# A change to a kernel

A Trainium2 kernel in Tile. Each change is traced through the code before it is run; then its result is given, and at the end why.

## The inputs

From the reference program:

~~~python
D_MODEL = 1024
BATCH = 1
SEQ = 256
DEPTH = 2
GRID_W = 64
CTX_LEN = 256
RET_HEADS = 4
RET_HD = 128
RET_W = RET_HEADS * RET_HD
RET_CHUNK = 128
RET_GN_EPS = 1e-5
NA_HEADS = 8
NA_HD = 64
NA_W = NA_HEADS * NA_HD
NA_KR_MAX = 8
NA_KC = 16
MIX_W = RET_W + NA_W
IN_W = 4 * RET_W + 3 * NA_W
RWKV_HD = 64
RWKV_HEADS = D_MODEL // RWKV_HD
DECAY_LORA = 64
AAA_LORA = 64
GATE_LORA = 160
RWKV_GN_EPS = 64e-5
FFN_HIDDEN = 2816
N_EXPERTS = 8
TOP_K = 2
EXPERT_HIDDEN = 3584
N_EVEN = (DEPTH + 1) // 2
N_ODD = DEPTH // 2
ROPE_BASE = 10000.0
NORM_EPS = 1e-6
F32 = jnp.float32
kernel_name = 'hybrid_retention_natten_rwkv7_moe_dit'
~~~

The reference program's inputs, by name, type and shape:

~~~text
x: float32 [1, 256, 1024]
c: float32 [1, 1024]
ctx: float32 [1, 256, 1024]
c_ctx: float32 [1024]
ada_w: float32 [2, 1024, 6144]
ada_b: float32 [2, 6144]
norm_mix_w: float32 [2, 1024]
norm_ffn_w: float32 [2, 1024]
ev_w_in: float32 [1, 1024, 3584]
ev_ret_decay_f: float32 [1, 4]
ev_ret_decay_b: float32 [1, 4]
ev_ret_gn_w: float32 [1, 512]
ev_na_qn_w: float32 [1, 64]
ev_na_kn_w: float32 [1, 64]
ev_na_rpb: float32 [1, 8, 15, 31]
ev_w_out: float32 [1, 1024, 1024]
ev_ffn_w13: float32 [1, 1024, 5632]
ev_ffn_w2: float32 [1, 2816, 1024]
od_mu: float32 [1, 6, 1024]
od_w_rkv: float32 [1, 3, 1024, 1024]
od_w0: float32 [1, 2, 1024]
od_w1: float32 [1, 2, 1024, 64]
od_w2: float32 [1, 2, 64, 1024]
od_a0: float32 [1, 2, 1024]
od_a1: float32 [1, 2, 1024, 64]
od_a2: float32 [1, 2, 64, 1024]
od_g1: float32 [1, 1024, 160]
od_g2: float32 [1, 160, 1024]
od_k_k: float32 [1, 1024]
od_k_a: float32 [1, 1024]
od_r_k: float32 [1, 1024]
od_ln_w: float32 [1, 1024]
od_ln_b: float32 [1, 1024]
od_w_o: float32 [1, 1024, 1024]
od_router: float32 [1, 1024, 8]
od_moe_w13: float32 [1, 8, 1024, 7168]
od_moe_w2: float32 [1, 8, 3584, 1024]
~~~

## The kernel

This version passes the check below. Parts that the changes do not touch are left out, as marked.

~~~python
from contextlib import ExitStack
import concourse.bass as bass
import concourse.tile as tile
from concourse import mybir
from concourse._compat import with_exitstack
F32 = mybir.dt.float32
F32R = mybir.dt.float32r
BF16 = mybir.dt.bfloat16
I32 = mybir.dt.int32
AF = mybir.ActivationFunctionType
ALU = mybir.AluOpType
AX = mybir.AxisListType
PSUM = bass.MemoryType.PSUM
D = 1024
KC = 8
ADA_PE = (4, 5, 6)
NTOK = 512
LAT = 256
FFC = 22
NE = 8
EH = 3584
# ... lines 22 to 28 stand in the diff
VOFF, NV = {}, 0
for _n, _w in _VCOLS:
    VOFF[_n] = NV
    NV += _w
_CCOLS = [("ident", 128), ("blkones", 128), ("iota", 128), ("tri", 128), ("mask", 256), ("reset", 512),
          ("tokcol", 8)]
COFF, NC_A = {}, 0
# ... lines 36 to 43 left out
class Plan:
    def __init__(self, bufs):
        self.bufs, self.units, self.count = bufs, [], {}
        self.written, self.readers, self.users = {}, {}, {}
    def new(self, tag):
        n = self.count[tag] = self.count.get(tag, -1) + 1
        return tag, n
    def add(self, eng, cost, fn, r=(), w=(), mb=0, after=()):
# ... lines 52 to 62 left out
        for x in (*r, *w):
            if x[0] in self.bufs:
                assert self.count[x[0]] - x[1] < self.bufs[x[0]], x
                old = x[1] - self.bufs[x[0]]
                while old >= 0 and (x[0], old) not in self.users:
# ... lines 68 to 70 left out
        self.units.append((eng, cost, fn, deps - {i, None}, mb))
    def run(self):
        units = self.units
        n = len(units)
        after = [[] for _ in range(n)]
        for i, x in enumerate(units):
            for j in x[3]:
                after[j].append(i)
# ... lines 79 to 85 left out
        at, start, on = [0.0] * n, [0.0] * n, [None] * n
# ... lines 87 to 99 left out
        for _ in range(n):
# ... lines 101 to 135 left out
def body(ctx: ExitStack, tc: tile.TileContext, A, out, dbg=None):
    nc = tc.nc
    V, S, G, T = nc.vector, nc.scalar, nc.gpsimd, nc.tensor
    cp = ctx.enter_context(tc.tile_pool(name="cp", bufs=1))
# ... lines 140 to 145 left out
    ps = ctx.enter_context(tc.tile_pool(name="ps", bufs=8, space=PSUM))
    def bank(name="bank"):
        return ps.tile([128, 512], F32, tag="bank", name=name)
# ... lines 149 to 170 left out
    ident = ccol("ident")
# ... lines 172 to 181 left out
    xs = [cp.tile([128, KC, LAT], F32, name="xl"), cp.tile([128, KC, LAT], F32, name="xc")]
    def load_raw(ap, n=2048):
        raw = wq.get("rp", wq["p"]).tile([128, 2048], F32, tag="raw", name="raw", bufs=wq["raw"])
        nc.sync.dma_start(raw[:, :n], ap)
        return raw
    def split(src, shape, tag, eng=None, bufs=None, pool=None, n=None):
# ... lines 188 to 196 left out
        T.matmul(dst, ah, bh, start=start, stop=False)
        T.matmul(dst, ah, bl, start=False, stop=False)
        T.matmul(dst, al, bh, start=False, stop=stop)
# ... lines 200 to 207 left out
    def ws_split(raw, j, kn=KC, eng=None):
# ... lines 209 to 244 left out
        raw = load_raw(A["ada"][l, b])
# ... lines 246 to 255 left out
        raw = load_raw(A["adac"][i]).rearrange("p (k m) -> p k m", k=KC)
# ... lines 257 to 279 left out
    def rms_rstd(pool, n, b=None):
# ... lines 281 to 284 left out
        rs = pool.tile([128, NTOK], F32, tag="rs", name="rs", bufs=1)
# ... lines 286 to 288 left out
    def norm_mod(pool, l, which, n, hf=None, ssq=None, lo_eng=None, each=None):
        rs = rms_rstd(pool, n, ssq)
# ... lines 291 to 296 left out
        for k in range(KC):
# ... lines 298 to 301 left out
            if hf is None:
                f = pool.tile([128, NTOK], F32, tag="tmp", name="nf", bufs=5)
                dst = [f[:, s * LAT:(s + 1) * LAT] for s in range(ns)]
            else:
                dst = hf(k)
# ... lines 307 to 328 left out
    with tc.tile_pool(name="st", bufs=1) as wq["rp"]:
# ... lines 330 to 342 left out
        raw = load_raw(A["w_rq"][0])
# ... lines 344 to 348 left out
    at = ExitStack()
# ... lines 350 to 387 left out
    def ev_nqk(which):
# ... lines 389 to 404 left out
        two = []
        return f
    def tm_linear(name, dst, between=None):
        banks = [bank("tm") for _ in range(4)]
        for kh in range(2):
# ... lines 410 to 445 left out
        S.activation(e1, dc[0], AF.Exp, scale=lg[:, h:h + 1])
        S.activation(e2, dc[1], AF.Exp, scale=lg[:, 4 + h:5 + h])
# ... lines 448 to 514 left out
        S.activation(f, yt, AF.Copy, scale=vcol("gnw", h))
    mf, live = {}, []
# ... lines 517 to 585 left out
    def residual(l, gate, n, ssq=None):
# ... lines 587 to 601 left out
    ws_linear(wblocks("w_outa", 0, 2), lambda k: mix[k], NTOK, residual(0, 2, NTOK), per_block=4, kn=4,
              between=att_tick)
# ... lines 604 to 614 left out
    for gi, gk in enumerate((8, 8, 6)):
        hid = []
# ... lines 617 to 639 left out
    NP, NG = 2, 4
# ... lines 641 to 672 left out
    def mixed(s, k, n, tag, bufs, pool, eng=None):
# ... lines 674 to 681 left out
    def k_outer(ap, s, nm, n):
        raw = load_raw(ap, nm * 1024)
        ws = [split(raw[:, j * 1024:(j + 1) * 1024].rearrange("p (k m) -> p k m", k=KC), [128, KC, 128], "w",
# ... lines 685 to 696 left out
    def ev_k(m, b):
# ... lines 698 to 702 left out
        S.activation(kr, b, AF.Copy, scale=vcol("k_k", m))
        S.activation(sq, kr, AF.Square)
        def rest():
            b2 = bank("kss")
            T.matmul(b2, blkones, sq, start=True, stop=True)
            V.tensor_scalar(sq, b2, 1e-24, None, op0=ALU.max)
            S.activation(sq, sq, AF.Ln, scale=65536.0)
            tc.keep_in_program_order(S.activation(sq, sq, AF.Exp, scale=-0.5, bias=eps6[:, 3:4]))
            V.scalar_tensor_tensor(kr, kr, -1.0, sq, op0=ALU.mult, op1=ALU.mult)
# ... lines 712 to 715 left out
    for b in range(2):
        raw = load_raw(A["wk"][b])
        ws4 += [ws_split(raw, j) for j in range(2)]
    kb = [bank("kb") for _ in range(4)]
    xk = []
    def k_chunk(k):
        x2 = xx[:, k].rearrange("p (s t) -> p s t", s=2)
        G.tensor_add(x2, hpad[:, k, :, 0:LAT], hpad[:, k, :, 2:LAT + 2])
        V.scalar_tensor_tensor(x2, x2, 0.5, hv[k], op0=ALU.mult, op1=ALU.subtract)
        xk.append(mixed(1, k, NTOK, "xa", 8, pp, eng=V))
# ... lines 726 to 730 left out
    late.extend([ev_later(m, kb[m]) for m in range(4)])
    ws_linear(wblocks("wk", 2, 4), lambda k: xk[k], NTOK, lambda m, b: ev_later(4 + m, b))
    b, = k_outer(A["lora1"][0], 3, 1, NTOK)
# ... lines 734 to 737 left out
    b, = k_outer(A["lora1"][1], 4, 1, NTOK)
    S.copy(lora[:, 1], b)
    nc.scalar.dma_start(dlora, lora)
    xr = [mixed(0, k, LAT, "xr", 8, hpp) for k in range(KC)]
    rts = [xs[1][:, p] for p in range(KC)]
    xv = []
    def next_xv():
        if len(xv) < KC:
            xv.append(mixed(2, len(xv), NTOK, "xa", 8, pp))
    ws_linear(wblocks("wr", 0, NG), lambda k: xr[k], LAT, lambda m, b: S.copy(rts[m], b[:, :LAT]) and None, between=next_xv)
    flush_late()
    bs = k_outer(A["g1"], 5, 2, LAT)
# ... lines 750 to 752 left out
    ph.close()
    wps.close()
    open_weights(2, 2, reuse_waits="tile")
    rw = ExitStack()
    rw.enter_context(tc.manual_schedule())
    gp_ = rw.enter_context(tc.tile_pool(name="gp", bufs=1, reuse_waits="tile"))
# ... lines 759 to 765 stand in the diff
    pieces = [(p, z) for p in range(KC) for z in range(2)]
    ch3 = lambda a: a.rearrange("p (c t) -> p c t", t=CH)
    og = xs[1]
    MAP = dict(lo=("rp", [128, 2, NTOK], 1), lo2=("rp", [128, 2, 128], 2), sa=("rp", [128, 2, NTOK], 2), Y=("rp", [128, 2, NTOK], 2), Lc=("rp", [128, NTOK], 2),
               X0=("rp", [128, NTOK], 2), PR=("rp", [128, LAT], 2), BK=("rp", [128, 8, 2, CH], 2),
               XR=("rp", [128, 1280], 3), bon=("rp", [128, LAT], 2), SK=("rp", [128, 4, 2, CH], 2),
               TK=("rp", [128, 8, 128], 1), vf=("rp", [128, 2, NP, 64], 2),
               Lt=("gp", [128, 8, NP, CH], 1), Ld=("gp", [128, 2, 8, NP, CH], 1), Lo=("gp", [128, 8, NP, 32], 2),
               un=("gp", [128, 32, 32], 1), um=("gp", [128, 32, 32], 1), ut=("gp", [128, 256], 1),
               wt=("gp", [128, 512], 1),
               UV=("bp", [128, 2, 4, 2, 128], 2), Sd=("bp", [128, NP * 64], 3), rec=("bp", [128, 2, W_LAT + 128], 3), X=("bp", [128, NP * 128], 2),
               ro=("ro", [128, 4, 512], 1), mu=("ro", [128, 3, 2, NP, 2], 1),
               lnt=("bp", [128, 2, NP, 2, 64], 1), vt=("bp", [128, 2, 2, NP, 64], 1),
               Yo=("ro", [128, 2, KC, 2, 64], 1),
# ... lines 780 to 786 stand in the diff
               bp3=("ps", [128, 512], 2), bg=("ps", [128, 512], 1), bxu=("ps", [128, 512], 2),
               bsn=("ps", [128, 512], 2), by=("ps", [128, 512], 1))
    pl_ = Plan({k: v[2] for k, v in MAP.items()})
    u, new = pl_.add, pl_.new
# ... lines 791 to 797 stand in the diff
        if k not in slots:
            pl = {"rp": rp, "gp": gp_, "wp": wq["p"], "ps": ps}.get(pool) or pools[pool]
            slots[k] = pl.tile(shape, F32R if b[0] in SPLIT else F32, tag="bank" if pool == "ps" else SAME.get(b[0], f"{b[0]}{k[1]}"),
                               name=f"{b[0]}{k[1]}", **({} if pool == "ps" else {"bufs": 1}))
        return slots[k]
    def values(g):
        raw = new("raw")
        u("SP", .1, lambda: nc.sync.dma_start(t(raw), A["wv"][g]), w=[raw], mb=1)
        wh, wl = [new("wh"), new("wh")], [new("wl"), new("wl")]
        for i in range(2):
            src = lambda i=i: t(raw)[:, i * 1024:(i + 1) * 1024].rearrange("p (k m) -> p k m", k=4)
            u("ACT", .95, lambda i=i, src=src: S.copy(t(wh[i]), src()), r=[raw], w=[wh[i]])
            u(either(1.1), 0, lambda e, i=i, src=src: VG[e].tensor_sub(t(wl[i]), src(), t(wh[i]).bitcast(F32)), r=[raw, wh[i]],
              w=[wl[i]])
        for t2 in range(2):
            b = new("bg")
            def unit(i, tt, t2=t2, b=b):
                o = (2 * t2 + tt) * 128
                for k in range(4):
                    mm3(t(b)[:, tt * 256:(tt + 1) * 256], xv[4 * i + k][0][:, o:o + 128], xv[4 * i + k][1][:, o:o + 128],
                        t(wh[i])[:, k], t(wl[i])[:, k], i == 0 and k == 0 and tt == 0, i == 1 and k == 3 and tt == 1)
            def out(tt, f, b=b):
                S.copy(t(f), t(b)[:, tt * 256:(tt + 1) * 256].rearrange("p (a h i) -> p h a i", h=2, a=NP))
            for i in range(2):
                for tt in range(2):
                    u("PE", 1.4, lambda i=i, tt=tt, f=unit: f(i, tt), r=[wh[i], wl[i], ("xv",)], w=[b])
# ... lines 824 to 831 left out
    def decays(i, d):
# ... lines 833 to 836 left out
        if z == 0:
            lo2s[p] = new("lo2")
            u("SP", .1, lambda lo2=lo2s[p]: nc.sync.dma_start(
                t(lo2), A["lora2"].rearrange("p (a d) -> p a d", a=2)[:, :, p * 128:(p + 1) * 128]), w=[lo2s[p]], mb=.13)
        lo2 = lo2s[p]
        for j in range(2):
# ... lines 843 to 845 left out
            u("ACT", .6, lambda j=j, b=b: S.activation(t(sa)[:, j], t(b), AF.Tanh, scale=.5,
                                                       bias=hb[:, j * 16 + z * 8 + p:j * 16 + z * 8 + p + 1]), w=[b, (*sa, j)])
        u({"ACT": .45, "POOL": 1.0}, 0, lambda e: (S.activation(t(sa)[:, 0], t(sa)[:, 0], AF.Copy, scale=.5, bias=.5) if e == "ACT" else
                   VG[e].tensor_scalar(t(sa)[:, 0], t(sa)[:, 0], .5, .5, op0=ALU.mult, op1=ALU.add)), w=[sg])
# ... lines 850 to 853 left out
        u("DVE", .62, lambda: V.tensor_tensor_scan(t(Lc), ccol("reset"), t(sa)[:, 0], 0.0, op0=ALU.mult, op1=ALU.add),
          r=[sg], w=[Lc])
        for j, x in enumerate((X0, al)):
            u("ACT", .6, lambda j=j, x=x: S.activation(t(X0) if j == 0 else t(sa)[:, 1], t(sa)[:, 1], AF.Identity,
                                                       scale=bka[:, j, p:p + 1], bias=bka[:, 2 + j, p:p + 1]),
# ... lines 859 to 897 left out
            u("DVE", .4, lambda: V.scalar_tensor_tensor(t(bon), t(bon), vcol("r_k", p), rts[p], op0=ALU.mult,
                                                        op1=ALU.mult), r=[("rts", p)], w=[(*bon, 0), (*bon, 1)])
    def products(i, d):
# ... lines 901 to 911 left out
        dst = lambda: t(Lt)[:, :, pl] if z == 0 else t(Ld)[:, 1, :, pl]
# ... lines 913 to 925 left out
            u("DVE", .35, lambda h=h, bv=bv: V.tensor_mul(XAv(XR)[HR[1 - h], 0:4, h], bv()[HR[1 - h], :, 0],
                                                         mk(0, HR[1 - h], 4)), w=[b, (*XR, 1 - h, h, 0)])
            u("DVE", .35, lambda h=h, bv=bv: V.tensor_mul(t(SK)[:, :, h], bv()[:, :, 1], mk(1, slice(0, 128), 4)),
              w=[b, (*SK, h)])
# ... lines 930 to 942 left out
                u("DVE", .35, lambda h=h, v=v: V.tensor_mul(XAv(XR)[HR[1 - h], 4:8, h], v()[HR[1 - h]],
                                                           mk(0, HR[1 - h], 4)), w=[b, (*XR, 1 - h, h, 1)])
# ... lines 945 to 984 left out
    def solve(g):
# ... lines 986 to 1004 left out
            u({"DVE": c, "POOL": 2 * c}, 0, lambda e, n=n, s=s, tv=tv: VG[e].tensor_mul(
                tv(), t(un)[:, s + 1:, s:s + 1].to_broadcast([128, n, s + 1]),
                t(um)[:, s:s + 1, :s + 1].to_broadcast([128, n, s + 1])), r=[un, um], w=[ut])
            u({"DVE": c, "POOL": 2 * c}, 0, lambda e, s=s, tv=tv: VG[e].tensor_add(t(um)[:, s + 1:, :s + 1], t(um)[:, s + 1:, :s + 1], tv()), r=[ut],
              w=[um])
# ... lines 1010 to 1019 left out
        for z in range(2):
# ... lines 1021 to 1034 left out
            def second(z=z, b2=b2):
                for c in range(8):
                    for pl in range(NP):
                        o = (c * NP + pl) * 32
                        for h in range(2):
                            rhs = Mt[r2[h], 0, c, pl, 32:64] if z == 0 else M[r1[h], 1, c, pl, 0:32]
                            T.matmul(t(b2)[rb[z][h], o:o + 32], t(wt)[ra[z][h], o:o + 32], rhs, start=True, stop=True)
            u("PE", 1.05, second, r=[*ms, ("Mt", 0), ("Mt", 1), (*wt, z)], w=[b2])
            def back(z=z, b2=b2):
                for h in range(2):
                    dst = cl(Mt[r1[h], 0])[:, :, 32:64] if z == 0 else cl(M[r2[h], 1])[:, :, 0:32]
# ... lines 1046 to 1060 left out
    YO = ("Yo", 0)
    def recurrence(g):
        gp = slice(g * NP, (g + 1) * NP)
        direct = g == NG - 1
        UVs = {}
        def load_v(seg):
            UV = UVs[seg] = new("UV")
# ... lines 1068 to 1072 left out
        for n in range(8):
# ... lines 1074 to 1106 left out
            for z in range(2):
                oi, nx = ([(*UVs[1 - k // 4], "own", k, z, h) for h in range(2)] if k < 8 else None for k in (n, n + 1))
                src = [(*rec, z), *[(*UV, "V", z, h) for h in range(2)], *oi]
# ... lines 1110 to 1173 left out
            if seg == 0:
                for z in range(2):
                    def take_y(z=z, yb=yb, n=n, ci=ci):
                        q = HR[ci[z] % 2]
                        yv = t(YO)[q, ci[z] // 2, gp].rearrange("p a h i -> p h a i")
                        src = t(yb)[q, :256].rearrange("p (h a i) -> p h a i", h=2, a=NP)
# ... lines 1180 to 1190 left out
    def readout(g):
        gp = slice(g * NP, (g + 1) * NP)
# ... lines 1193 to 1205 left out
        def gate():
# ... lines 1207 to 1220 left out
        ys = lambda k: t(YO)[:, k, gp].rearrange("p a h i -> p (a h) i")
        mk = lambda j, k: t(mu)[:, j, k].rearrange("p a h -> p (a h)")
        for k in range(2):
            u("DVE", .35, lambda k=k: V.tensor_reduce(mk(0, k), ys(k), axis=AX.X, op=ALU.add),
              r=[("Yc", g, 2 * k), ("Yc", g, 2 * k + 1)], w=[(*mu, 0)])
        u("DVE", .08, lambda: V.tensor_scalar(fl(t(mu)[:, 0]), fl(t(mu)[:, 0]), 1.0 / 64, None, op0=ALU.mult), w=[(*mu, 0)])
        for k in range(2):
            u("DVE", .35, lambda k=k: V.tensor_sub(
                t4(yn)[:, k].rearrange("p a h i -> p (a h) i"), ys(k),
                mk(0, k).rearrange("p (a b) -> p a b", b=1).to_broadcast([128, n8, 64])), r=[(*mu, 0)], w=[yn])
        u("ACT", .52, lambda: S.activation(y3(t4(y2)), y3(t4(yn)), AF.Square), r=[yn], w=[y2])
        u("DVE", .62, lambda: V.tensor_reduce(fl(t(mu)[:, 1]), y3(t4(y2)), axis=AX.X, op=ALU.add), r=[y2], w=[(*mu, 1)])
        u("DVE", .08, lambda: V.tensor_scalar(fl(t(mu)[:, 2]), fl(t(mu)[:, 1]), 1.0 / 64, 64e-5, op0=ALU.mult, op1=ALU.add),
          r=[(*mu, 1)], w=[(*mu, 2)])
        u("POOL", 1.6, lambda: rsqrt_small(fl(t(mu)[:, 2])), w=[(*mu, 2)])
        u("DVE", .62, lambda: V.tensor_mul(
            yw(t4(yn)), yw(t4(yn)), t(lnt)[:, 0].rearrange("p b h i -> p (b h i)").rearrange(
                "p (a w) -> p a w", a=1).to_broadcast([128, 2, W])), r=[lnt, y2], w=[yn])
        u("DVE", .62, lambda: V.tensor_mul(y3(t4(yn)), y3(t4(yn)), col(t(mu)[:, 2])), r=[(*mu, 2)], w=[yn])
# ... lines 1240 to 1245 left out
        def turn():
            for pl in range(NP):
                for k in range(2):
                    o = pl * LAT + k * 128
                    T.transpose(t(tb)[:, o:o + 128], t4(yn)[:, k, pl].rearrange("p h i -> p (h i)"), ident)
        u("PE", .8, turn, r=[yn], w=[tb])
        u("DVE", .62, lambda: V.tensor_mul(og[:, gp].rearrange("p a t -> p (a t)"), t(tb), tg(gs)), r=[gs],
          w=[tb, *[("rts", p) for p in range(g * NP, g * NP + NP)]])
    ts = ExitStack()
    ogi = {}
    x0 = xs[0]
# ... lines 1257 to 1270 left out
    def cut_rest():
        pr.close()
        pools["tp"] = ts.enter_context(tc.tile_pool(name="tp", bufs=1, reuse_waits="tile"))
    def tail():
        wb, wbl, LD = new("wbh"), new("wbl"), new("Ld")
# ... lines 1276 to 1279 left out
            u("DVE", .35, lambda: V.scalar_tensor_tensor(x0[:, m], t(b)[:, :LAT], mcol[1, 0][:, 16 + m:17 + m], x0[:, m],
                                                         op0=ALU.mult, op1=ALU.add), w=[b, ("x", m)])
        rwt, rs = new("rw"), new("rs")
        b0 = new("bg")
        def shift():
            for k in range(KC):
                T.matmul(t(b0)[:, :NE], sh[:, k:k + 1].to_broadcast([128, 128]), rt[:, k], start=(k == 0), stop=(k == KC - 1))
        u("PE", 1.8, shift, r=[TP], w=[b0])
        u("ACT", .1, lambda: S.copy(shl, t(b0)[:, :NE]), w=[b0, ("shl",)])
        for j in range(4):
            for i in range(2):
# ... lines 1291 to 1293 left out
                u("SP", .1, lambda j=j, i=i, tw=tw: nc.sync.dma_start(tw().rearrange("p k c -> p (k c)"),
                                                                       A["wo"][j][:, i * 1024:i * 1024 + 1024]),
                  r=[TP], w=[raw], mb=.52)
                h, l = new("wah"), new("wal")
                split_to(lambda h=h: t(h), lambda l=l: t(l), lambda tw=tw: tw()[:, :6], h, l, .85, [raw])
                split_to(lambda m=m: t(wb)[:, m], lambda m=m: t(wbl)[:, m], lambda tw=tw: tw()[:, 6:],
                         (*wb, m), (*wbl, m), .35, [raw])
# ... lines 1301 to 1309 left out
        for m in range(KC):
            b = new("bp3")
            def rest(m=m, b=b):
                for k in range(2):
                    mm3(t(b)[:, :LAT], t(wb)[:, m, k], t(wbl)[:, m, k], t(ogi[6 + k][0]), t(ogi[6 + k][1]), k == 0, k == 1)
            u("PE", .66, rest, r=[(*wb, m), (*wbl, m), *ogi[6], *ogi[7]], w=[b])
            residual_add(m, b)
            sq, yx = ssa if m == 0 else (*UN, m % 2), (*UN, 2 + m % 2)
            u("ACT", .3, lambda m=m, yx=yx: S.activation(tu(yx), x0[:, m], AF.Copy, scale=al[:, m:m + 1]), r=[("x", m)],
              w=[yx])
            u("ACT", .3, lambda m=m, sq=sq: S.activation(tu(sq), x0[:, m], AF.Square), r=[("x", m)], w=[sq])
            if m:
                u(either(.35), 0, lambda e, sq=sq: VG[e].tensor_add(t(ssa), t(ssa), tu(sq)), r=[sq], w=[ssa])
            def turn(m=m, yx=yx):
                for k in range(2):
                    T.transpose(t(yb[2 * k + m // 4])[:, m % 4 * 128:m % 4 * 128 + 128], tu(yx)[:, k * 128:k * 128 + 128],
                                ident)
            def logits(m=m, yx=yx):
                for k in range(2):
                    T.matmul(t(lg)[:, k * NE:k * NE + NE], tu(yx)[:, k * 128:k * 128 + 128], rt[:, m],
                             start=m == k == 0, stop=m == KC - 1 and k == 1)
            u("PE", .25, turn, r=[yx], w=[yb[m // 4], yb[2 + m // 4]])
            u("PE", .43, logits, r=[yx], w=[lg])
        u(None, 0, open_expert_weights, after=[k for k, v in MAP.items() if v[0] == "tp"], w=[("wp",)])
        sb = new("bg")
        def sums():
            for k in range(2):
                T.matmul(t(sb)[:, k:k + 1], t(ssa)[:, k * 128:k * 128 + 128], ones[:, 0:1], start=True, stop=True)
        u("PE", .43, sums, r=[ssa], w=[sb])
# ... lines 1339 to 1354 stand in the diff
        sv = lambda: t(same)[:, :128].rearrange("p (k e f) -> p k e f", k=2, e=NE)
        def pairs(i):
            a = rw_(0).rearrange("p k (e f) -> p k e f", f=1) if i else rw_(0).rearrange("p k (f e) -> p k f e", f=1)
            return a.to_broadcast([128, 2, NE, NE])
        lows = low.rearrange("p (k e) f -> p k e f", k=1).to_broadcast([128, 2, NE, NE])
        for k in range(2):
            u("DVE", .09, lambda k=k: V.scalar_tensor_tensor(
                rw_(0)[:, k], t(lg)[:, k * NE:k * NE + NE], t(rs)[:, 0, k:k + 1], shl, op0=ALU.mult, op1=ALU.add),
              r=[("shl",), (*rs, 0)], w=[lg, (*rwt, 0)])
        u("DVE", .2, lambda: V.tensor_tensor(sv(), pairs(0), pairs(1), op=ALU.is_equal), r=[(*rwt, 0)], w=[same])
        u("DVE", .2, lambda: V.tensor_tensor(mv(0), pairs(0), pairs(1), op=ALU.is_gt), r=[(*rwt, 0)], w=[(*more, 0)])
        u("DVE", .2, lambda: V.tensor_mul(mv(1), sv(), lows), r=[same], w=[(*more, 1)])
        u("DVE", .35, lambda: V.tensor_reduce(rw_(1).rearrange("p k e -> p (k e)"), tu(more).rearrange(
            "p (a b) -> p a b", b=2 * NE), axis=AX.X, op=ALU.add), r=[(*more, 0), (*more, 1)], w=[(*rwt, 1)])
        rb, ib = new("bg"), new("wt")
        before = lambda i: t(ib).bitcast(BF16)[:, i * 128:i * 128 + 128]
        selb = lambda i: t(ib).bitcast(BF16)[:, 256 + i * NE:256 + i * NE + NE]
        u("POOL", .3, lambda: G.tensor_copy(before(0), ccol("tri")), r=[TP], w=[(*ib, 0)])
        u("POOL", .3, lambda: G.tensor_copy(before(1), ones), r=[TP], w=[(*ib, 1)])
        def ranks():
            for k in range(3):
                for v in range(min(k + 1, 2)):
                    T.matmul(t(rb)[:, k * NE:k * NE + NE], before(v != k), selb(v), start=(v == 0),
                             stop=(v == min(k, 1)))
        chosen = lambda dst: V.tensor_scalar(dst, rw_(1).rearrange("p k e -> p (k e)"), 1.5, None, op0=ALU.is_lt)
        u("DVE", .08, lambda: chosen(t(ib).bitcast(BF16)[:, 256:256 + 2 * NE]), r=[(*rwt, 1)], w=[(*ib, 2)])
        u("DVE", .08, lambda: chosen(t(sel).rearrange("p k e -> p (k e)")), r=[(*rwt, 1)], w=[sel])
        u("PE", .5, ranks, r=[(*ib, i) for i in range(3)], w=[rb])
        u("DVE", .09, lambda: V.tensor_copy(t(rank).rearrange("p t e -> p (t e)"), t(rb)[:, :2 * NE]), w=[rb, rank])
        u("DVE", .09, lambda: V.tensor_copy(t(cnt)[:, :NE], t(rb)[:, 2 * NE:3 * NE]), w=[rb, cnt])
        u("DVE", .09, lambda: V.tensor_reduce(t(cnt)[:, NE:], t(cnt)[:, :NE], axis=AX.X, op=ALU.max), w=[cnt])
        u("DVE", .09, lambda: V.tensor_copy(cnti, t(cnt)), w=[cnt])
        b3 = lambda a: a.rearrange("p (a b) -> p a b", b=1).to_broadcast([128, 2, NE])
        R = [(*rs, 1)]
        def small(fn, eng="DVE", r=(), w=()):
            u(eng, .09, fn, r=r, w=[*R, *w])
        small(lambda: V.tensor_reduce(rv(1), rw_(0), axis=AX.X, op=ALU.max), r=[(*rwt, 0)])
        small(lambda: V.tensor_sub(rw_(2), rw_(0), b3(rv(1))), r=[(*rwt, 0)])
        small(lambda: S.activation(rw_(3), rw_(2), AF.Exp), "ACT")
        small(lambda: V.tensor_mul(rw_(4), rw_(3), t(sel)), r=[sel])
# ... lines 1395 to 1413 stand in the diff
    def ring_load(i):
        nc.sync.dma_start(ring[i // 2 % (RING // 2)][:, i % 2], order[i % len(order)])
    def to_experts():
        bs.close()
        add_ring(wps.enter_context(tc.tile_pool(name="wr", bufs=1, side="right", reuse_waits="tile")), RAWS)
    def open_expert_weights():
        ts.close()
        add_ring(wps.enter_context(tc.tile_pool(name="ws", bufs=1, side="right", reuse_waits="tile")), RAWS2)
    def switch():
        wps.close()
        pa.close()
        pools["ro"] = wps.enter_context(tc.tile_pool(name="ro", bufs=1, side="right", reuse_waits="tile"))
        pools["bp"] = bs.enter_context(tc.tile_pool(name="bp", bufs=1, side="right", reuse_waits="tile"))
# ... lines 1427 to 1435 left out
    ds = [{} for _ in pieces]
# ... lines 1437 to 1454 left out
      after=[k for k, v in MAP.items() if v[0] == "bp"])
    load_early = lambda a, b, r, w=(): [u("SP", .1, lambda i=i: ring_load(i), r=r, w=[("early", i), *w], mb=1) for i in range(a, b)]
    load_early(0, RAWS, [MQ])
    tail()
    load_early(RAWS, RAWS + RAWS2, [("wp",)])
    pl_.run()
    rw.close()
    l1.close()
# ... lines 1463 to 1488 stand in the diff
    def experts(blk):
        first = 128 * blk
        base = blk * len(order)
        if blk:
            V.tensor_scalar(rank, rank, float(-first), None, op0=ALU.add)
        def slots(dst, t, e, n):
            V.tensor_scalar(dst, ccol("iota", 0, n).rearrange("p (a s) -> p a s", a=1).to_broadcast([128, dst.shape[1], n]),
                            rank[:, t, e:e + 1], sel[:, t, e:e + 1], op0=ALU.is_equal, op1=ALU.mult)
# ... lines 1497 to 1513 stand in the diff
                    dst = x[:, m].rearrange("p e s -> p (e s)")
                    if k:
                        S.activation(dst, src, AF.Identity, bias=sh[:, m:m + 1])
# ... lines 1517 to 1551 stand in the diff
            h, lo = wcut[cuts[0] % NW]
            S.copy(h, src)
# ... lines 1554 to 1612 stand in the diff
                if x >= 2:
# ... lines 1614 to 1630 stand in the diff
                                       op0=ALU.mult, op1=ALU.add)
        loaded = RING
# ... lines 1633 to 1695 stand in the diff
        experts(1)
    me.close()
    wps.close()
def _consts():
    import numpy as np
    f = np.float32
# ... lines 1702 to 1705 left out
    put("ident", np.eye(128, dtype=f))
# ... lines 1707 to 1718 left out
    for i in range(128):
        base, r = i // 64 * 64, i % 64
        if r < 32:
            perm[base + r + 32, i] = -1.0
        else:
            perm[base + r - 32, i] = 1.0
# ... lines 1725 to 1739 left out
def prep(inp):
# ... lines 1741 to 1748 left out
    o["ada"] = C(g["ada_w"].transpose(0, 2, 1).reshape(2, 24, 2, 128, D).transpose(0, 1, 3, 2, 4).reshape(2, 24, 128, 2048))
# ... lines 1750 to 1752 left out
    two = lambda v: np.concatenate([v, v])[:, None]
    bc = lambda v: np.broadcast_to(v, (128, 4))
    o["lower"] = C(np.broadcast_to((np.arange(NE)[None] < np.arange(NE)[:, None]).astype(f).reshape(NE * NE), (128, NE * NE)))
    parts = [col(g["ada_b"][0]), col(g["ada_b"][1]), col(g["norm_mix_w"][0]), col(g["norm_mix_w"][1]),
# ... lines 1757 to 1761 left out
    def ws(w, pb=2):
# ... lines 1763 to 1782 left out
    ro = qr[None] - qr[:, None] + 7
# ... lines 1784 to 1800 left out
    m13 = g["od_moe_w13"][0].reshape(NE, 2, 4, 128, 2, 14, 256)
# ... lines 1802 to 1804 left out
def kernel(**inputs):
# ... lines 1806 to 1810 left out
    A = {n: nc.dram_tensor("in_" + n, a.shape, mybir.dt.from_np(a.dtype), kind="ExternalInput").ap()
# ... lines 1812 to 1816 left out
    got = np.asarray(r.results[0]["out_0"])
    return np.ascontiguousarray(got.transpose(2, 1, 0).reshape(1, LAT, D))
~~~

## The check

Each version is built for the chip and then run in the instruction-level simulator with its race detector on. The run must end, and the outputs must be finite and agree with the reference within bounds. A version can fail by a data race, a semaphore race, a deadlock, NaN or inf, wrong values, a read of memory that it has not written, or a refusal by the build. The simulator fills memory that was never written with NaN and refuses most reads of bytes that still belong to an earlier tile. Tile gives a tile its slot at its first write; tiles of one tag take their slots in the order in which the code first writes them, while other ready work may be reordered; a deadlock over slots is found when the kernel is built.

## Change 1, to the kernel above

~~~diff
--- before.py
+++ after.py
@@ -22,7 +22,7 @@
 CH = 64
 DECAY_C = 0.6065306597126334
 LN2 = 0.6931471805599453
-RAWS, RAWS2, RAWS3 = 8, 4, 2
+RAWS, RAWS2 = 8, 4
 _VCOLS = [("ada_b0", 48), ("ada_b1", 48), ("nmw0", 8), ("nmw1", 8), ("nfw0", 8), ("nfw1", 8),
           ("gnw", 4), ("qnw", 1), ("knw", 1), ("mu", 48), ("w0", 16), ("a0", 16), ("k_k", 8), ("k_a", 8),
           ("r_k", 8), ("decf", 4), ("decb", 4)]
@@ -759,7 +759,7 @@
     bs, pr = ExitStack(), ExitStack()
     rp = pr.enter_context(tc.tile_pool(name="rp", bufs=1, reuse_waits="tile"))
     pools = {}
-    SPLIT = ("wh", "wl", "ogh", "ogl", "wah", "wal", "wbh", "wbl", "hth", "htl")
+    SPLIT = ("wh", "wl", "ogh", "ogl", "wah", "wal", "wbh", "wbl", "xs1")
     M = gp_.tile([128, 2, 8, NP, CH], F32, name="M")
     Mt = gp_.tile([128, 2, 8, NP, CH], F32, name="Mt")
     PC = q1.tile([128, 2, 8, KC], F32, name="PC")
@@ -780,7 +780,7 @@
                ogh=("tp", [128, LAT], KC), ogl=("tp", [128, LAT], KC), wo=("tp", [128, KC, 128], 2),
                wah=("tp", [128, 6, 128], 2), wal=("tp", [128, 6, 128], 2), wbh=("tp", [128, KC, 2, 128], 1),
                wbl=("tp", [128, KC, 2, 128], 1), ssa=("gp", [128, LAT], 1),
-               hth=("ro", [128, 2, D], 1), htl=("ro", [128, 2, D], 1), rw=("gp", [128, 5, 2, NE], 1),
+               ht=("ro", [128, 2, D], 1), xs1=("ro", [128, 2, KC, 128], 1), rw=("gp", [128, 5, 2, NE], 1),
                rs=("gp", [128, 4, 2], 1), sel=("ro", [128, 2, NE], 1), gate=("ro", [128, 2, NE], 1),
                rank=("ro", [128, 2, NE], 1), cnt=("ro", [128, NE + 1], 1),
                raw=("wp", [128, 2048], wq["raw"]), wh=("wp", [128, 4, 256], wq["w"]), wl=("wp", [128, 4, 256], wq["w"]),
@@ -791,7 +791,7 @@
     slots = {}
     VG = {"DVE": V, "POOL": G}
     either = lambda c: {"DVE": c, "POOL": 2 * c}
-    SAME = {"hth": "Yo0", "htl": "ro0"}
+    SAME = {"ht": "Yo0", "xs1": "ro0"}
     def t(b):
         pool, shape, n = MAP[b[0]]
         k = b[0], b[1] % n
@@ -1339,16 +1339,13 @@
         rv = lambda i: t(rs)[:, i]
         u("DVE", .08, lambda: V.tensor_scalar(rv(0), t(sb)[:, 0:2], 1.0 / D, 1e-6, op0=ALU.mult, op1=ALU.add), w=[sb, (*rs, 0)])
         u("POOL", .8, lambda: rsqrt_small(rv(0)), w=[(*rs, 0)])
-        hth, htl = new("hth"), new("htl")
+        ht = new("ht")
         sel, gate, rank, cnt = (new(n) for n in ("sel", "gate", "rank", "cnt"))
         for k in range(2):
             for half in range(2):
                 b, c = yb[2 * k + half], slice(half * 512, half * 512 + 512)
-                u("ACT", .5, lambda k=k, b=b, c=c: S.activation(t(hth)[:, k, c], t(b), AF.Copy, scale=t(rs)[:, 0, k:k + 1]),
-                  r=[(*rs, 0)], w=[b, (*hth, k, half)])
-                u("DVE", .65, lambda k=k, b=b, c=c: V.scalar_tensor_tensor(
-                    t(htl)[:, k, c], t(b), t(rs)[:, 0, k:k + 1], t(hth)[:, k, c].bitcast(F32), op0=ALU.mult,
-                    op1=ALU.subtract), r=[(*rs, 0), (*hth, k, half)] + ([sel] if k else []), w=[b, (*htl, k, half)])
+                u("ACT", .5, lambda k=k, b=b, c=c: S.activation(t(ht)[:, k, c], t(b), AF.Copy, scale=t(rs)[:, 0, k:k + 1]),
+                  r=[(*rs, 0)], w=[b, (*ht, k, half)])
         rw_ = lambda i: t(rwt)[:, i]
         more, same = (*UN, 0), new("ut")
         mv = lambda i: tu(more).rearrange("p (k e i f) -> p k e i f", k=2, e=NE, i=2)[:, :, :, i]
@@ -1395,19 +1392,27 @@
         small(lambda: V.tensor_reduce(rv(2), rw_(4), axis=AX.X, op=ALU.add))
         small(lambda: V.reciprocal(rv(3), rv(2)))
         small(lambda: V.tensor_mul(t(gate), rw_(4), b3(rv(3))), w=[gate])
-        got.extend(t_ for t_ in (hth, htl, sel, gate, rank))
+        got.extend(t_ for t_ in (ht, sel, gate, rank))
     got = []
     MQ = ("mq",)
     PAIRS = 7
-    order = []
-    for n in range(NE * PAIRS + 1):
-        if n < NE * PAIRS:
-            e, j = n // PAIRS, n % PAIRS * 2
-            order += [A["m13"][e, j + c, kh] for kh in range(2) for c in range(2)]
-        if n:
-            e, j = (n - 1) // PAIRS, (n - 1) % PAIRS * 2
-            order += [A["m2"][e, j + c] for c in range(2)]
-    ring, RING = [], RAWS + RAWS2 + RAWS3
+    GROUPS = [(g, g + NE // 2) for g in range(NE // 2)]
+    NP_ = NE * PAIRS
+    def where(n):
+        g, r = n // (2 * PAIRS), n % (2 * PAIRS)
+        return g, r % 2, GROUPS[g][r % 2], r // 2
+    order, up_at, down_at, used = [], [], [], []
+    for n in range(NP_ + 2):
+        if n < NP_:
+            _, _, e, j = where(n)
+            up_at.append(len(order))
+            order += [A["m13"][e, 2 * j + c, kh] for kh in range(2) for c in range(2)]
+        if n >= 2:
+            _, _, e, j = where(n - 2)
+            down_at.append(len(order))
+            order += [A["m2"][e, 2 * j + c] for c in range(2)]
+        used.append(len(order))
+    ring, RING = [], RAWS + RAWS2
     def add_ring(pool, n):
         for i in range(n // 2):
             ring.append(pool.tile([128, 2, 2048], F32, name=f"ring{len(ring)}"))
@@ -1463,26 +1468,22 @@
     me = ExitStack()
     me.enter_context(tc.manual_schedule())
     mp = me.enter_context(tc.tile_pool(name="mp", bufs=1))
-    hth, htl, sel, gate, rank = (t(x) for x in got)
-    add_ring(mp, RAWS3)
-    for i in range(RING - RAWS3, RING):
-        ring_load(i)
-    NP_ = NE * PAIRS
+    ht, sel, gate, rank = (t(x) for x in got)
     HALF = [slice(0, 64), slice(64, 128)]
-    gu = [bank(f"gu{i}") for i in range(3)]
-    hT = [bank("hT0"), bank("hT1")]
-    ye = [bank("ye0"), bank("ye1")]
-    misc = bank("misc")
-    xg = [og.rearrange("p k (i e s) -> p k i e s", i=2, e=2)[:, :, i] for i in range(2)]
-    hid = [mp.tile([128, 2, 128], F32, name=f"hid{i}") for i in range(2)]
-    xs_ = [mp.tile([128, KC, 128], F32R, name=f"xs{k}") for k in range(2)]
-    oh0 = mp.tile([128, 2, 2, 64], F32R, name="oh0")
-    oh = mp.tile([128, 2, 2, 64], F32R, name="oh")
-    ohT = [mp.tile([128, LAT], F32R, name=f"ohT{i}") for i in range(2)]
-    gsl = [mp.tile([128, 1], F32, name=f"gsl{i}") for i in range(2)]
-    es = [[mp.tile([128, 256], F32, name=f"es{i}{c}") for c in range(2)] for i in range(2)]
-    hids = [mp.tile([128, 4, 128], F32R, name=f"hids{k}") for k in range(2)]
-    ysp = [[mp.tile([128, 512], F32R, name=f"ys{o}{k}") for k in range(2)] for o in range(2)]
+    gu = [bank(f"gu{c}") for c in range(2)]
+    ye = [[bank(f"ye{s}{o}") for o in range(2)] for s in range(2)]
+    hT, misc = bank("hT"), bank("misc")
+    xg = [og.rearrange("p k (i s c) -> p k i s c", i=2, s=2)[:, :, i] for i in range(2)]
+    hid = [mp.tile([128, 2, 128], F32, name=f"hid{s}") for s in range(2)]
+    xs1 = mp.tile([128, 2, KC, 128], F32R, name="xs1")
+    xs_ = [[mp.tile([128, KC, 128], F32R, name=f"xs{k}") for k in range(2)], [xs1[:, k] for k in range(2)]]
+    oh0 = mp.tile([128, 2, 2, 64], F32, name="oh0")
+    oh = [mp.tile([128, 2, 2, 64], F32, name=f"oh{s}") for s in range(2)]
+    ohT = [mp.tile([128, LAT], F32, name=f"ohT{s}") for s in range(2)]
+    gsl = [mp.tile([128, 1], F32, name=f"gsl{s}") for s in range(2)]
+    es = [mp.tile([128, 256], F32, name=f"es{c}") for c in range(2)]
+    hids = [[mp.tile([128, 4, 128], F32R, name=f"hids{s}{k}") for k in range(2)] for s in range(2)]
+    ys = [[mp.tile([128, 512], F32, name=f"ys{s}{o}") for o in range(2)] for s in range(2)]
     NW = 3
     wcut = [[mp.tile([128, 2, 512], F32R, name=f"w{p}{i}") for p in "hl"] for i in range(NW)]
     more, cuts = [None] * NE, [0]
@@ -1497,17 +1498,15 @@
         def rows_of(dst, oh, n, q):
             for k in range(2):
                 m = 2 * q + k
-                for i in range(2):
-                    for t in range(2):
-                        T.matmul(dst[:, k * n:(k + 1) * n], (hth, htl)[i][:, t, m * 128:(m + 1) * 128], oh(t),
-                                 start=(i == t == 0), stop=(i == t == 1))
-        def gather0(e):
-            x = xg[e // 2 % 2]
-            for k in range(2):
                 for t in range(2):
-                    slots(oh0[:, t, k:k + 1], t, e + k, 64)
+                    T.matmul(dst[:, k * n:(k + 1) * n], ht[:, t, m * 128:(m + 1) * 128], oh(t), start=(t == 0), stop=(t == 1))
+        def gather0(g):
+            x = xg[g % 2]
+            for s in range(2):
+                for t in range(2):
+                    slots(oh0[:, t, s:s + 1], t, GROUPS[g][s], 64)
             for q in range(4):
-                b = (misc, hT[1])[q % 2] if e == 0 else misc
+                b = (misc, hT)[q % 2] if g == 0 else misc
                 rows_of(b, lambda t: oh0[:, t].rearrange("p e s -> p (e s)"), 128, q)
                 for k in range(2):
                     m, src = 2 * q + k, b[:, k * 128:(k + 1) * 128]
@@ -1517,35 +1516,34 @@
                     else:
                         V.tensor_scalar(dst, src, sh[:, m:m + 1], None, op0=ALU.add)
                 yield
-        def gather1(e):
+        def gather1(n):
+            g, s, e, _ = where(n)
             for t in range(2):
-                slots(oh[:, t].rearrange("p (a c) s -> p a (c s)", a=1), t, e, 128)
-            x = xg[e // 2 % 2][:, :, e % 2]
-            S.copy(xs_[0][:, :, :64], x)
-            V.tensor_sub(xs_[1][:, :, :64], x, xs_[0][:, :, :64].bitcast(F32))
+                slots(oh[s][:, t].rearrange("p (a c) s -> p a (c s)", a=1), t, e, 128)
+            x, (h, l) = xg[g % 2][:, :, s], xs_[s]
+            S.copy(h[:, :, :64], x)
+            V.tensor_sub(l[:, :, :64], x, h[:, :, :64].bitcast(F32))
             for q in range(4):
-                rows_of(misc[:, q * 128:(q + 1) * 128], lambda t: oh[:, t, 1], 64, q)
+                rows_of(misc[:, q * 128:(q + 1) * 128], lambda t: oh[s][:, t, 1], 64, q)
             for i in range(2):
-                x = es[e % 2][i].rearrange("p (k s) -> p k s", k=4)
+                x = es[i].rearrange("p (k s) -> p k s", k=4)
                 V.tensor_tensor(x, misc[:, i * 256:i * 256 + 256].rearrange("p (k s) -> p k s", k=4),
                                 sh[:, i * 4:i * 4 + 4].rearrange("p (k s) -> p k s", s=1).to_broadcast([128, 4, 64]), op=ALU.add)
-                d = [xs_[p][:, i * 4:i * 4 + 4, 64:] for p in range(2)]
+                d = [p[:, i * 4:i * 4 + 4, 64:] for p in (h, l)]
                 S.copy(d[0], x)
                 V.tensor_sub(d[1], x, d[0].bitcast(F32))
-        def prepare(e, split=False):
-            ohf = oh.bitcast(F32)
+        def prepare(n, split=False):
+            _, s, e, _ = where(n)
             if not split:
                 for t in range(2):
-                    slots(oh[:, t], t, e, 64)
-            v = lambda t: ohf[:, t].rearrange("p c s -> p (c s)")
+                    slots(oh[s][:, t], t, e, 64)
+            v = lambda t: oh[s][:, t].rearrange("p c s -> p (c s)")
             for t in range(2):
                 T.transpose(misc[:, t * 128:(t + 1) * 128], v(t), ident)
             for t in range(2):
                 T.matmul(misc[:, 256:257], v(t), gate[:, t, e:e + 1], start=(t == 0), stop=(t == 1))
-            S.copy(ohT[e % 2], misc[:, :LAT])
-            V.tensor_copy(gsl[e % 2], misc[:, 256:257])
-        def slot_of(n):
-            return (0 if n == 0 else 4 + 6 * (n - 1)), 8 + 6 * n if n < NP_ - 1 else 4 + 6 * n
+            S.copy(ohT[s], misc[:, :LAT])
+            V.tensor_copy(gsl[s], misc[:, 256:257])
         def raw(i):
             return ring[(base + i) // 2 % (RING // 2)][:, (base + i) % 2]
         def cut(src):
@@ -1554,59 +1552,55 @@
             (G if cuts[0] % 6 == 3 else V).tensor_sub(lo, src, h.bitcast(F32))
             cuts[0] += 1
             return h, lo
-        def gated(s, g):
-            S.activation(s, g[:, :256], AF.Silu)
-            V.tensor_mul(s, s, g[:, 256:])
-        def up(n, between=lambda: None):
-            e = n // PAIRS
-            g, w, x = gu[n % 2], slot_of(n)[0], xg[e // 2 % 2][:, :, e % 2]
+        def gated(c, g):
+            S.activation(es[c], g[:, :256], AF.Silu)
+            V.tensor_mul(es[c], es[c], g[:, 256:])
+        def gates(n, split):
+            for c in range(2 if split else 1):
+                gated(c, gu[c if split else n % 2])
+        def up(n):
+            g, s, e, _ = where(n)
+            w, x = up_at[n], xg[g % 2][:, :, s]
             for k in range(KC):
-                if k == 4:
-                    between()
                 for c in range(2):
-                    T.matmul(g[HALF[c]], x[:, k], raw(w + k // 4 * 2 + c)[:, k % 4 * 512:k % 4 * 512 + 512], start=(k == 0),
+                    T.matmul(gu[s][HALF[c]], x[:, k], raw(w + k // 4 * 2 + c)[:, k % 4 * 512:k % 4 * 512 + 512], start=(k == 0),
                              stop=(k == KC - 1))
-            gated(es[n % 2][0], g)
-        def up_split(n, between=lambda: None):
-            w = slot_of(n)[0]
+            gates(n, False)
+        def up_split(n):
+            w, x = up_at[n], xs_[n % 2]
             for k in range(KC):
-                if k == 4:
-                    between()
                 ws = cut(ring[(base + w + k // 4 * 2) // 2 % (RING // 2)][:, :, k % 4 * 512:k % 4 * 512 + 512])
-                for i, (x, part) in enumerate(((0, 0), (0, 1), (1, 0))):
+                for i, (h, part) in enumerate(((0, 0), (0, 1), (1, 0))):
                     for c in range(2):
-                        T.matmul(gu[c], xs_[x][:, k], ws[part][:, c], start=(k == i == 0), stop=(k == KC - 1 and i == 2))
+                        T.matmul(gu[c], x[h][:, k], ws[part][:, c], start=(k == i == 0), stop=(k == KC - 1 and i == 2))
         def turn(n):
             for i in range(2):
-                T.transpose(hT[0][:, i * 128:(i + 1) * 128], es[n % 2][0][:, i * 128:(i + 1) * 128], ident)
-            S.copy(hid[n % 2], hT[0][:, :256].rearrange("p (a s) -> p a s", a=2))
+                T.transpose(hT[:, i * 128:(i + 1) * 128], es[0][:, i * 128:(i + 1) * 128], ident)
+            S.copy(hid[n % 2], hT[:, :256].rearrange("p (a s) -> p a s", a=2))
         def turn_split(n):
             for c in range(2):
                 for i in range(2):
-                    T.transpose(hT[c][:, i * 128:(i + 1) * 128], es[n % 2][c][:, i * 128:(i + 1) * 128], ident)
-                src = hT[c][:, :256].rearrange("p (a s) -> p a s", a=2)
-                d = [h[:, 2 * c:2 * c + 2] for h in hids]
-                S.copy(d[0], src)
-                V.tensor_sub(d[1], src, d[0].bitcast(F32))
-        def out_of(e, o):
-            y, g = ye[o], gsl[e % 2]
-            S.activation(ysp[o][0], y, AF.Copy, scale=g)
-            V.scalar_tensor_tensor(ysp[o][1], y, g, ysp[o][0].bitcast(F32), op0=ALU.mult, op1=ALU.subtract)
+                    T.transpose(hT[:, (2 * c + i) * 128:(2 * c + i + 1) * 128], es[c][:, i * 128:(i + 1) * 128], ident)
+            h, l = hids[n % 2]
+            src = hT.rearrange("p (a s) -> p a s", a=4)
+            S.copy(h, src)
+            V.tensor_sub(l, src, h.bitcast(F32))
+        def out_of(n, o):
+            S.activation(ys[n % 2][o], ye[n % 2][o], AF.Copy, scale=gsl[n % 2])
         def down(n):
-            e, j = n // PAIRS, n % PAIRS
-            h, w = hid[n % 2], slot_of(n)[1]
+            _, s, e, j = where(n)
             for c in range(2):
                 for i in range(2):
                     for o in range(2):
-                        T.matmul(ye[0][HALF[o]], h[:, i, c * 64:c * 64 + 64],
-                                 raw(w + c)[:, i * 1024 + o * 512:i * 1024 + o * 512 + 512], start=(j == c == i == 0),
+                        T.matmul(ye[s][0][HALF[o]], hid[s][:, i, c * 64:c * 64 + 64],
+                                 raw(down_at[n] + c)[:, i * 1024 + o * 512:i * 1024 + o * 512 + 512], start=(j == c == i == 0),
                                  stop=(j == PAIRS - 1 and c == i == 1))
             if j == PAIRS - 1:
-                out_of(e, 0)
+                out_of(n, 0)
         def down_split(n, between=lambda: None):
-            e, j = n // PAIRS, n % PAIRS
-            w = slot_of(n)[1]
-            piece = lambda x: cut(raw(w + x // 2)[:, x % 2 * 1024:x % 2 * 1024 + 1024].rearrange("p (o m) -> p o m", o=2))
+            _, s, e, j = where(n)
+            piece = lambda x: cut(raw(down_at[n] + x // 2)[:, x % 2 * 1024:x % 2 * 1024 + 1024].rearrange(
+                "p (o m) -> p o m", o=2))
             ws = [piece(x) for x in range(2)]
             between()
             for x in range(4):
@@ -1614,17 +1608,15 @@
                     ws.append(piece(x))
                 for p, (h, part) in enumerate(((0, 0), (0, 1), (1, 0))):
                     for o in range(2):
-                        T.matmul(ye[o], hids[h][:, x], ws[x][part][:, o], start=(j == x == p == 0),
+                        T.matmul(ye[s][o], hids[s][h][:, x], ws[x][part][:, o], start=(j == x == p == 0),
                                  stop=(j == PAIRS - 1 and x == 3 and p == 2))
             if j == PAIRS - 1:
                 for o in range(2):
-                    out_of(e, o)
-        def scatter(e, q, split=False, last=False):
-            dst = ((misc, hT[1]), (gu[0], gu[1]), (gu[2], hT[0]))[q % 3 if last else 0]
-            for k in range(2):
-                for i in range(2):
-                    y, r = (ysp[i][k], slice(0, 128)) if split else (ysp[0][k], HALF[i])
-                    T.matmul(dst[i][:, :LAT], y[r, q * 128:(q + 1) * 128], ohT[e % 2][r], start=(k == 0), stop=(k == 1))
+                    out_of(n, o)
+        def scatter(g, s, q, split, dst):
+            for i in range(2):
+                y, r = (ys[s][i], slice(0, 128)) if split else (ys[s][0], HALF[i])
+                T.matmul(dst[i][:, :LAT], y[r, q * 128:(q + 1) * 128], ohT[s][r], start=True, stop=True)
             for i in range(2):
                 m = q + 4 * i
                 V.scalar_tensor_tensor(x0[:, m], dst[i][:, :LAT], mcol[1, 0][:, 40 + m:41 + m], x0[:, m],
@@ -1633,63 +1625,73 @@
         if blk:
             for i in range(RING):
                 ring_load(base + i)
-        def second(e):
+        def second(n):
+            e = where(n)[2]
             if more[e] is None:
                 more[e] = nc.values_load(cnti[0:1, e:e + 1], min_val=0, max_val=256)
             return tc.If(more[e] > first + 64)
-        def either_way(e, one, two):
-            with second(e) as c:
-                two()
+        def either_way(n, fn):
+            with second(n) as c:
+                fn(True)
             with c.Else():
-                one()
-        def gates(n):
-            for c in range(2):
-                gated(es[n % 2][c], gu[c])
-        def begin(n):
-            up_split(n)
-            gates(n)
+                fn(False)
+        def whole(n):
+            def fn(split):
+                if where(n)[3] == 3:
+                    prepare(n, split)
+                if split:
+                    up_split(n)
+                    down_split(n - 2, lambda: gates(n, True))
+                    turn_split(n)
+                else:
+                    up(n)
+                    down(n - 2)
+                    turn(n)
+            either_way(n, fn)
+        def first_of(n):
+            def fn(split):
+                if split:
+                    up_split(n)
+                    gates(n, True)
+                else:
+                    up(n)
+            either_way(n, fn)
+            if n >= 2:
+                either_way(n - 2, lambda split: (down_split if split else down)(n - 2))
+            either_way(n, lambda split: (turn_split if split else turn)(n))
+        def scatters(g, s, last=False):
+            def fn(split):
+                for q in range(4):
+                    dst = (gu, (misc, hT), ye[0])[q % (3 if last else 2)]
+                    scatter(g, s, q, split, dst)
+                    if last:
+                        nc.sync.dma_start(out[:, q:q + 5:4], x0[:, q:q + 5:4])
+            either_way(2 * PAIRS * g + s, fn)
         for _ in gather0(0):
             pass
         parts = iter(())
-        with second(0):
-            gather1(0)
-        either_way(0, lambda: up(0), lambda: begin(0))
-        for n in range(NP_):
-            e, j = n // PAIRS, n % PAIRS
-            if j < PAIRS - 1:
-                def one():
-                    if j == 2:
-                        prepare(e)
-                    up(n + 1, lambda: turn(n))
-                    down(n)
-                def two():
-                    if j == 2:
-                        prepare(e, True)
-                    up_split(n + 1, lambda: turn_split(n))
-                    down_split(n, lambda: gates(n + 1))
-                either_way(e, one, two)
+        for s in range(2):
+            with second(s):
+                gather1(s)
+        for n in range(NP_ + 2):
+            if n < NP_:
+                g, s, e, j = where(n)
+                if 1 < n + 1 < NP_ and not where(n + 1)[3]:
+                    with second(n + 1):
+                        gather1(n + 1)
+                (whole if j else first_of)(n)
             else:
-                if e + 1 < NE:
-                    with second(e + 1):
-                        gather1(e + 1)
-                either_way(e, lambda: turn(n), lambda: turn_split(n))
-                if e + 1 < NE:
-                    either_way(e + 1, lambda: up(n + 1), lambda: begin(n + 1))
-                either_way(e, lambda: down(n), lambda: down_split(n))
-            for _ in range(6):
-                if loaded < len(order):
-                    ring_load(base + loaded)
-                    loaded += 1
-            if e and j < 4:
-                either_way(e - 1, lambda: scatter(e - 1, j), lambda: scatter(e - 1, j, True))
-            if e % 2 and e + 1 < NE and j == 1:
-                parts = gather0(e + 1)
-            next(parts, None)
-        def ends(split):
-            for q in range(4):
-                scatter(NE - 1, q, split, True)
-                nc.sync.dma_start(out[:, q:q + 5:4], x0[:, q:q + 5:4])
-        either_way(NE - 1, lambda: ends(False), lambda: ends(True))
+                either_way(n - 2, lambda split: (down_split if split else down)(n - 2))
+                scatters(len(GROUPS) - 1, n - NP_, n > NP_)
+            while loaded < min(len(order), RING + used[n]):
+                ring_load(base + loaded)
+                loaded += 1
+            if n < NP_:
+                if g and j == 1:
+                    scatters(g - 1, s)
+                if s and j == 1 and g + 1 < len(GROUPS):
+                    parts = gather0(g + 1)
+                next(parts, None)
     experts(0)
     cv = nc.values_load(cnti[0:1, NE:NE + 1], min_val=0, max_val=256)
     with tc.If(cv > 128):
~~~

### Trace

1. Hunks in order.
   - `RAWS3` goes and `RING` becomes 12.
   - `SPLIT`, `MAP` and `SAME`: `hth`/`htl` give way to `ht` (F32, slot "Yo0") and an `xs1` entry (slot "ro0").
   - Tail: one ACT unit per bank writes `ht`; the DVE `htl` units go.
   - `order`: experts are paired (g, g+4), with `up_at`, `down_at` and `used`, and down blocks lag two steps.
   - Expert setup: eight banks are renamed (`gu` 2, `ye` 4, `hT`, `misc`). `mp` tiles change: `xs1`, `xs_`, `oh`, `es`, `hids` and `ys`.
   - Gather, prepare, up, turn, down and scatter are indexed by s = n % 2.
   - The main loop now runs to `NP_ + 2`.

2. Ring. `order` gets 4 entries for n=0 and 4 for n=1, then 6 each for n=2..55, then 2 and 2: 8+324+4 = 336. `up_at` is 0, 4, 8, 14, ..., always even, so the paired view in `up_split` is aligned. `down_at[0]` is 12. After trip n the loop loads while `loaded < min(len(order), RING + used[n])`. Entry i reuses the place of entry i−12, which is below `used[n]` and therefore read. Trip 0 needs 4 of the 12 loaded, and a middle trip needs 6 more than `used[n-1]`. For the second block, base 336 gives 168 pairs, and 168 % 6 = 0. `load_early(0, RAWS, ...)` and `load_early(RAWS, RAWS + RAWS2, ...)` fill all 12 entries. The ring holds.

3. PSUM count and reuse. 2+4+1+1 = 8 banks meet `bufs=8`. `up(n)` writes both halves of `gu[s]`, and `gates` reads `gu[n % 2]`. Since 2·PAIRS = 14 is even, s equals n % 2. `down` accumulates in `ye[s][0]`, opened at j=0 and read at j=6 by `out_of`. For n=14, `down(12)` ends expert 0 and `down(14)` restarts `ye[0][0]` on trip 16. The last scatter borrows `ye[0]` on trip 57, after `out_of(54)` on trip 56.

4. Could scatter's two row tiles meet in one bank? For the unsplit path i=0 uses rows 0-63 into `dst[0]`, and i=1 uses rows 64-127 into `dst[1]`. Each pair names two distinct banks: `(gu, (misc, hT), ye[0])`. The Trainium skill's PSUM page forbids different row tiles in one bank at once; the pairs keep them apart.

5. Are `es`, `hid` and `hids` overwritten early? In `whole` the order is `up(n)`, `down(n - 2)`, `turn(n)`: `hid[s]` is read by the down before the turn rewrites it. `es` is written by gates and read by the turn. `gather1(n + 1)` uses `es` before the trip's up and after the previous turn. `hT` now holds four 128-column transposes, exactly 512 columns. Values line up.

6. `oh`, `ohT` and `ys`. `prepare` runs at j=3 (trips 6 and 7) and rewrites `ohT[s]`. The previous group's scatter runs at j=1 (trips 16 and 17 for group 0), before group 1's prepare at trips 20 and 21. `ys[0]` is written on trip 14 and read on trip 16. `gather0(1)` starts at trip 3 and finishes its four parts by trip 6, ahead of `gather1(14)` on trip 13. No stale read is found.

7. Tail. `ht` is [128, 2, 1024] F32, 8192 bytes, the size of `Yo` ([128, 2, 8, 2, 64]). The ACT units read `rs` and the bank and write `ht`; the removed units wrote only `htl`, whose readers also go. Matmuls on `ht` with F32 `oh` have matching dtypes. The `xs1` entry of `MAP` is never passed to `new` in any printed line, so no tile comes of it there.

8. `mp` space. Before: ring 16, `hid` 2, `xs_` 8, `oh0` 1, `oh` 1, `ohT` 2, `es` 4, `hids` 4, `ysp` 8, `wcut` 24 = 70 KiB. After, if every tile had its own slot: 2+8+8+1+2+2+2+8+8+24 = 65 KiB. Space shrinks.

9. Do all `mp` tiles get their own slots? The pool has `bufs=1` and no tile in it gives a tag. Tiles of one tag share the pool's `bufs` slots where, as here, no tile gives a `bufs=` of its own. The passing code makes `hid0`/`hid1` and `ohT0`/`ohT1` in comprehensions with only `name=` to tell them apart, and both of a pair are live together with `bufs=1`; so the given name serves as the tag there.

10. Now the new names. `xs1 = mp.tile([128, 2, KC, 128], F32R, name="xs1")` has tag "xs1". The next line holds `mp.tile([128, KC, 128], F32R, name=f"xs{k}") for k in range(2)`, which yields "xs0" and, at k=1, "xs1" again. Two tiles, 8 KiB and 4 KiB, share one tag with one slot. Before the change only the pair xs0, xs1 existed in this pool.

11. First writes. `for s in range(2): with second(s): gather1(s)`. For s=0, `V.tensor_sub(l[:, :, :64], ...)` writes `xs_[0][1]`, the small tile, which takes the single "xs1" slot. For s=1, `S.copy(h[:, :, :64], x)` writes `xs1[:, 0]`, the big tile, and needs that slot.

12. Can the small tile be released by then? Its release depends on all its accessors. `up_split(0)` reads `x[h][:, k]` with h=1, and so do `up_split(2)` up to trip 12; later gathers for s=0 (trip 13 onward) write it again. All are written after `gather1(1)`. The big tile's accessors on trips 1, 3, ... alternate with them. The write in `gather1(1)` waits on a release that follows later instructions, and those stand behind it, under `manual_schedule` and across `If` blocks that are scheduled as units.

13. Would run-time values avoid it? The `If` bodies are built whether or not they are taken, so slot allocation meets both tiles on every input. Taking the other tile first changes nothing, since both live through the whole expert loop.

14. Forecast. Ring, banks, scatter and data order close; the one fault found is the doubled name "xs1" in a one-slot pool. It is certain on every schedule, provided names act as tags as step 9 shows, and it should be met when the kernel is built, as a deadlock over slots in `gather1(1)`.

Verdict before the run: it deadlocks (chance of passing: 9 in 100).

### Result

The version deadlocked.

~~~text
DeadlockException: Deadlock detected!
Tile oh0_11192 (needed by I-11256, BassTileConditionalBlock from kernel.py::1674) is waiting for a slot of tag 'oh0' (without tag= or offset=, a tile's tag is its name) of pool 'mp' (bufs=1); all of that tag's slots are held by oh0_11191.
If the tiles on a line above must be live at the same time, raise bufs= for their tag or give some of them another tag.
  line 1816, in kernel: with tile.TileContext(nc) as tc:
~~~

## Trying a fix

The message says that `oh0_11192` waits for tag 'oh0' of pool 'mp', whose single slot `oh0_11191` holds. Step 9's rule gives the cause: the tag is the name. The change turned `oh` into a list named `f"oh{s}"`, so its first member is "oh0", like the existing `oh0`. `gather0(0)` writes the existing tile first. `gather1(0)`, in an `If` block, then needs the slot for `oh[0]`, while `gather0(1)` still uses the old tile from trip 3 on. The two lives overlap, so each needs its own slot. Step 10's "xs1" clash is the same slip and would stop `gather1(1)` next. Renaming the two single tiles keeps both lists as written; raising `bufs=` would enlarge every tag. The other printed `mp` names differ.

~~~diff
--- before.py
+++ after.py
@@ -1476,7 +1476,7 @@
     xg = [og.rearrange("p k (i s c) -> p k i s c", i=2, s=2)[:, :, i] for i in range(2)]
     hid = [mp.tile([128, 2, 128], F32, name=f"hid{s}") for s in range(2)]
-    xs1 = mp.tile([128, 2, KC, 128], F32R, name="xs1")
+    xs1 = mp.tile([128, 2, KC, 128], F32R, name="xpair")
     xs_ = [[mp.tile([128, KC, 128], F32R, name=f"xs{k}") for k in range(2)], [xs1[:, k] for k in range(2)]]
-    oh0 = mp.tile([128, 2, 2, 64], F32, name="oh0")
+    oh0 = mp.tile([128, 2, 2, 64], F32, name="ohpair")
     oh = [mp.tile([128, 2, 2, 64], F32, name=f"oh{s}") for s in range(2)]
     ohT = [mp.tile([128, LAT], F32, name=f"ohT{s}") for s in range(2)]
~~~

With distinct names, `oh0`, both members of `oh`, `xs1` and both small `xs` tiles have a slot each, so neither wait remains. The two shared slots become four, and the total is the 65 KiB of step 8, below the former 70 KiB. The ring, bank and scatter orders of steps 2 to 6 hold on a recount. The remaining risk is a fault that the deadlock hid, perhaps in a left-out line, so a pass is likely but not sure. Chance of passing: 85 in 100.

The patched version passed the check.

The patched version passed, which confirms that the two renames cure the reported stop; it was not run on a chip. The rename to "xpair" had no run of its own, so the "xs1" stop is not proven. "raising `bufs=` would enlarge every tag" is false: the message offers it "for their tag". Nothing that the change set out to do is given up. No printed line passes the "xs1" entry of `MAP` to `new`, with the patch or without it.

## Why change 1 failed

The rule that decides the case stands in the message, as step 9 had inferred: without `tag=` or `offset=` a tile's tag is its name, and tiles of one tag share the `bufs` slots. Before the change the split one-hot tile was named `oh` beside `oh0`, and `xs0` and `xs1` were the only `xs` names in `mp`, so nothing collided.

On a chip. The build stops while the instructions are being ordered, so no program exists and nothing reaches a chip.

The trace in hindsight. The forecast of a deadlock was right, but it named the wrong tile for the reported stop: the message blames "oh0", not "xs1".

Step 14 is false where it says "the one fault found is the doubled name "xs1"" and puts the stop "in `gather1(1)`". The code has two doubled names, and "oh0" is blocked already at `gather1(0)`. Step 10 checked only "xs1" among the new names.

The "xs1" collision is real in the printed code, and the patched version no longer has it. The space count of step 8 recounts correctly.

To carry over. When a change adds or renames tiles without `tag=` or `offset=`, expand every f-string name over its loop and compare the pool's full list, existing names and tags included. Where more tiles of one tag than its `bufs` must be live at the same time, the build stops with a deadlock over slots.
